# A change to a kernel

A Trainium2 kernel in raw Bass. Each change is traced through the code before it is run; then its result is given, and at the end why.

## The inputs

From the reference program:

~~~python
D_MODEL = 1024
BATCH = 1
SEQ = 512
DEPTH = 1
DEC_BATCH = 1
DEC_SEQ = 64
PAST_LEN = 128
CHUNK = 64
H_M = 4
HD_M = 128
D_M = H_M * HD_M
CONV_W = 4
H_FOX = 8
HD_FOX = 64
D_FOX = H_FOX * HD_FOX
FOX_BLOCK = 128
H_MEM = 4
HD_MEM = 128
D_MEM = H_MEM * HD_MEM
N_MEM = 256
N_BRANCH = 3
SPLIT_SIZES = (D_M, D_M, D_M, D_M, H_M, H_M, D_FOX, D_FOX, D_FOX, H_FOX, D_MEM, N_BRANCH * D_MODEL)
N_IN = 4 * D_M + 2 * H_M + 3 * D_FOX + H_FOX + D_MEM + N_BRANCH * D_MODEL
PEER_HEADS = 8
PEER_DQ = 256
N_KEYS = 128
N_EXPERTS = N_KEYS * N_KEYS
PEER_TOPK = 16
PEER_BLOCK = 256
EPS = 1e-6
kernel_name = 'hybrid_mlstm_fox_peer_stream'
~~~

The reference program's inputs, by name, type and shape:

~~~text
x_prompt: float32 [1, 512, 1024]
x_sample: float32 [1, 64, 1024]
mem_prompt: float32 [1, 256, 1024]
cache_fox_k: float32 [1, 1, 128, 8, 64]
cache_fox_v: float32 [1, 1, 128, 8, 64]
cache_fox_lf: float32 [1, 1, 128, 8]
state_mlstm_c: float32 [1, 1, 4, 128, 128]
state_mlstm_n: float32 [1, 1, 4, 128]
state_mlstm_m: float32 [1, 1, 4]
state_conv: float32 [1, 1, 3, 1024]
cache_mem_k: float32 [1, 1, 256, 4, 128]
cache_mem_v: float32 [1, 1, 256, 4, 128]
norm_mix: float32 [1, 1024]
w_in: float32 [1, 1024, 7184]
conv_w: float32 [1, 4, 1024]
conv_b: float32 [1, 1024]
b_m_i: float32 [1, 4]
b_m_f: float32 [1, 4]
norm_m_head: float32 [1, 512]
b_fox_f: float32 [1, 8]
norm_mem: float32 [1, 1024]
w_mem_kv: float32 [1, 1024, 1024]
w_up_m: float32 [1, 512, 1024]
w_up_f: float32 [1, 512, 1024]
w_up_c: float32 [1, 512, 1024]
w_out: float32 [1, 1024, 1024]
norm_ffn: float32 [1, 1024]
peer_wq: float32 [1, 1024, 2048]
peer_keys: float32 [1, 8, 2, 128, 128]
peer_u: float32 [1, 16384, 1024]
peer_v: float32 [1, 16384, 1024]
norm_final: float32 [1024]
~~~

## The kernel

This version passes the check below. Parts that the changes do not touch are left out, as marked.

~~~python
from contextlib import ExitStack
import concourse.bass as bass
from concourse import mybir
F32 = mybir.dt.float32
BF16 = mybir.dt.bfloat16
U32 = mybir.dt.uint32
ALU = mybir.AluOpType
ACT = mybir.ActivationFunctionType
AX = mybir.AxisListType
P = 128
D = 1024
KT = D // P
TP, TS = 512, 64
T = TP + TS
HALF = T // 2
NTT = 5
NMEM = 256
PAST = 128
HM, HF, HC = 4, 8, 4
# ... lines 20 to 22 left out
NPH = 8
NKEY = 128
TOPK = 16
NHC = NPH * 2
NCH = 128
GRP = 4
NG = NCH // GRP
# ... lines 30 to 39 left out
N_PROJ, N_GATE = 16, N_JP * 2 * NB
# ... lines 41 to 43 left out
U_PEER = U_WQ + NHC
U_V = U_PEER + NCH
RAW, RING = 4, 8
MQ, MK, FQ, FK, CQ, MO = 0, 4, 8, 12, 16, 20
FILL_SLOTS = [MO + k for k in range(4)] + [FQ + k for k in range(12)]
PRE_TILES = 4
FV_BANKS = {2: 0, 3: 1, 0: 4, 1: 5}
# ... lines 51 to 54 left out
LEAD = 6
GATE_SLOTS = 8
C_MIX, C_FFN, C_FIN, C_MEM, C_HEAD, C_CW, C_CB, C_ZB, C_IB = 0, 8, 16, 24, 32, 36, 68, 76, 77
N_PAR = 78
NSP = P
TD = T - NSP
NST = TOPK * NPH
NX = 16
TDX = TD - NX
XHALF = NX
N_XG = P // 2 // NX
RG = 6
NFT = 4
HP = P // 2
LH = NPH // 2
BODY = RING
# ... lines 71 to 81 stand in the diff
DVE_FIRST = 4
NBK = 6
LOADS_X = 100
X_DOT, X_GELU, X_COMB = 4, 64, 72
FIRST_W = {5: (0,), 6: (1,), 7: (2, 3)}
# ... lines 87 to 92 left out
def extras_before(c, first):
    return min(max((c - first + 1) // 2, 0), NX)
# ... lines 95 to 100 left out
def attention_items():
    items = [("fox", 2 * hp + hh, qi) for hp in range(HF // 2) for qi in range(NTT) for hh in range(2)]
    return items + [("mem", h, qi) for h in range(HC) for qi in range(NTT)]
# ... lines 104 to 111 left out
def out_index(i):
    nf = HF * NTT
    return i // 2 if i < nf else nf // 2 + i - nf
def norms_before(t):
# ... lines 116 to 119 left out
    h, first = (t - PRE_TILES) // 3, (t - PRE_TILES) % 3 == 0
    return max(h - 1, 0) if first else h
# ... lines 122 to 125 left out
def gate_pieces(i):
    n, first, total = (HF + HC) * NTT, 6 * N_PROJ + LEAD, 6 * N_GATE - LEAD
    return range(first + total * i // n, first + total * (i + 1) // n)
def gate_halves(i):
    return [p // 3 for p in gate_pieces(i) if p % 3 == 2]
def row_chunk(s):
# ... lines 132 to 142 left out
    during = N_STEP * DOTS_TWO // 2
    if d < during:
        return J_G * BODY + 2 + d * 2 * BODY // (DOTS_TWO * G_BODY)
# ... lines 146 to 150 left out
def program(nc, a, o):
    ctx = ExitStack()
    with ctx:
# ... lines 154 to 165 left out
        def sem(name):
            return ctx.enter_context(nc.semaphore(name))
        ps = ctx.enter_context(nc.psum_tensor("ps", [P, 8, 512], F32))
        xT = sb("xT", [P, KT, T], F32)
# ... lines 170 to 175 left out
        par = sb("par", [P, N_PAR], F32)
        ones = sb("ones", [P, P], F32)
        ident = sb("ident", [P, P], F32)
# ... lines 179 to 187 left out
        rx = sb("rx", [P, 2, NTT], F32)
        tails = sb("tails", [P, 2, KT, 3], F32)
        tot = sb("tot", [P, 2, NTT], F32)
        rT = sb("rT", [P, 2, NFT + 1], F32)
        ARENA = used[0]
# ... lines 193 to 201 left out
        mv = sb("mv", [P, NTT, 512], F32)
        fv = sb("fv", [P, NTT, 512], F32)
# ... lines 204 to 226 left out
        cS = sb("cS", [P, NTT, HM], F32)
# ... lines 228 to 245 left out
        GSB = P * TBLK * 4
# ... lines 247 to 276 left out
        hot1 = sb("hot1", [P, 2, GT // 2, P, 2], BF16)
        hot2 = sb("hot2", [P, 2, GT // 2, P, 2], BF16)
        hot_hi = sb("hot_hi", [P, 2, GT // 2, P, 2], BF16)
        hot_lo = sb("hot_lo", [P, 2, GT // 2, P, 2], BF16)
# ... lines 281 to 283 left out
        rowf = sb("rowf", [P, NST], F32)
        rowi = sb("rowi", [P, NST], U32)
        dots = place("dots", causal_at, [P, NST], F32)
        acts = place("acts", identb_at, [P, NST], F32)
        share = sb("share", [P, NST], F32)
        wsp = sb("wsp", [P, NST], F32)
        hb = sb("hb", [P, 2, TD], F32)
# ... lines 291 to 297 left out
        sel = sb("sel", [P, NX], F32)
        assert used[0] <= nc.sbuf_usable_end, used[0] - nc.sbuf_usable_end
        used[0] = LATE
        W_hi = sb("W_hi", [P, RING, TD], BF16)
        W_lo = sb("W_lo", [P, RING, TD], BF16)
        Gb = [sb("Gb0", [P, NBK, GRP, TBLK], F32)]
        Hb = [sb("Hb0", [P, GRP, TD], F32)]
        wb = sb("wb", [P, 2, TD], F32)
        assert used[0] <= HOT_END
        fin_y = place("fin_y", ARENA, [P, KT, T], F32)
        fin_sq = place("fin_sq", ARENA + GSB, [P, KT, T], F32)
        used[0] = ACT_HI
        Gb.append(sb("Gb1", [P, NBK, GRP, TBLK], F32))
        Hb.append(sb("Hb1", [P, GRP, TD], F32))
        accS = sb("accS", [P, D], F32)
        assert used[0] <= ACT_HI + 2 * KT * T * 2
        gd = nc.dram_tensor("gd", (NBK, P, NCH, TBLK), F32, kind="Internal").ap()
        hd = nc.dram_tensor("hd", (NG, P, GRP, TD), F32, kind="Internal").ap()
        gz = nc.dram_tensor("gz", (N_GATE, P, T), F32, kind="Internal").ap()
        raw_loaded = [sem(f"raw_loaded{i}") for i in range(RAW)]
        hi_ready, lo_ready, unit_used = sem("hi_ready"), sem("lo_ready"), sem("unit_used")
# ... lines 319 to 321 left out
        n_sq, n_add, n_ssq, n_rms, n_inv = sem("n_sq"), sem("n_add"), sem("n_ssq"), sem("n_rms"), sem("n_inv")
        n_scaled, n_hi, n_lo = sem("n_scaled"), sem("n_hi"), sem("n_lo")
# ... lines 324 to 349 left out
        v_ready, acc_done = sem("v_ready"), sem("acc_done")
        half_kept, tok_turned, rows_known = sem("half_kept"), sem("tok_turned"), sem("rows_known")
        rows_in = [sem(f"rows_in{i}") for i in range(RG)]
        dot_done, acts_done, wsp_done = sem("dot_done"), sem("acts_done"), sem("wsp_done")
        comb_done, sp_ready = sem("comb_done"), sem("sp_ready")
        r2_spread, r2_kept, xr_ready, h_scaled, h_hi, h_lo = (
            sem("r2_spread"), sem("r2_kept"), sem("xr_ready"), sem("h_scaled"), sem("h_hi"), sem("h_lo"))
        x_hi, x_lo, r0_spread, r0_kept = sem("x_hi"), sem("x_lo"), sem("r0_spread"), sem("r0_kept")
# ... lines 358 to 364 stand in the diff
        def _(sp):
            def load(src, slot, first, need):
                if not first:
                    sp.wait_ge(lo_ready, need)
                sp.dma_start(raw[:, slot, :], src).then_inc(raw_loaded[slot], 16)
            sp.dma_start(par[:, :], a["par"]).then_inc(par_in, 16)
            sp.wait_ge(x_in[2], 16)
            for n in range(2, RAW):
                load(a["units"][n], n, True, 0)
            sp.dma_start(mem_x[:, :, :], a["memT"]).then_inc(mem_in, 16)
            with sp.Fori(1, U_PEER // RAW) as i:
# ... lines 376 to 379 left out
            with sp.Fori(0, NCH // RAW) as i:
                for k in range(RAW):
                    load(a["u_units"][i * RAW + k], (U_PEER + k) % RAW, False, i * RAW + (U_PEER + k - RAW + 1))
            for k in range(GRP):
                load(a["v_units"][k], (U_V + k) % RAW, False, U_V + k - RAW + 1)
            def load_gh(g, pg, need):
                if need is not None:
                    sp.wait_ge(w_mul, need)
                sp.dma_start(Gb[pg][:, :, :, :].rearrange("e b c t -> e b (c t)"),
                             gd[:, :, bass.ds(g * GRP, GRP), :].rearrange("b e c t -> e b (c t)")).then_inc(gh_in[pg], 16)
                sp.dma_start(Hb[pg][:, :, :].rearrange("e c t -> e (c t)"),
                             hd[bass.ds(g, 1)].rearrange("o e c t -> (o e) (c t)")).then_inc(gh_in[pg], 16)
            def load_group(g, pg):
                load_gh(g, pg, (g - 1) * GRP)
                for k in range(GRP):
                    load(a["v_units"][g * GRP + k], (U_V + k) % RAW, False, g * GRP + (U_V + k - RAW + 1))
            for b in range(2):
                sp.wait_ge(b_written[b], NBK // 2 * PIECES * 16)
            sp.wait_ge(b_evac, N_STEP)
            for b in range(2):
                sp.wait_ge(h_written[b], 8 * (NCH - 2 * GRP))
            load_gh(0, 0, None)
            for k in range(GRP, 2 * GRP):
                load(a["v_units"][k], (U_V + k) % RAW, False, U_V + k - RAW + 1)
            sp.wait_ge(unit_used, U_V)
            load_gh(1, 1, None)
            with sp.Fori(0, (NG - 4) // 2) as i:
                for b in range(2):
                    load_group(i * 2 + 2 + b, b)
            for b in range(2):
# ... lines 410 to 419 stand in the diff
            pool.memset(ident[:, :], 0.0).then_inc(filled, 1)
            pool.memset(identb[:, :], 0.0).then_inc(filled, 1)
            pool.memset(causal[:, :], 1.0).then_inc(filled, 1)
            pool.memset(maskneg[:, :], 0.0).then_inc(filled, 1)
            pool.memset(epsb[:, :], EPS).then_inc(consts, 1)
# ... lines 425 to 429 left out
            for m in (ident, identb):
# ... lines 431 to 436 left out
            def low_half(n, k):
                pool.wait_ge(hi_ready, n + 1)
                pool.tensor_tensor(w_lo[:, k % RING, :], raw[:, k % RAW, :], w_hi[:, k % RING, :],
                                   ALU.subtract).then_inc(lo_ready, 1)
            def scaled_row(k):
                pool.wait_ge(r2_kept, 1)
                pool.tensor_tensor(proj[:, 8 + k, :], xT[:, k, :], wk[:, 1, :], ALU.mult).then_inc(xr_ready, 1)
            def scaled_low(k):
                pool.wait_ge(h_hi, k + 1)
                pool.wait_ge(h_scaled, k + 1)
                pool.tensor_tensor(act_lo[:, k, 0:TD], proj[:, 8 + k, 0:TD], act_hi[:, k, 0:TD], ALU.subtract).then_inc(h_lo, 1)
            pool.wait_ge(lo_ready, DVE_FIRST)
            pool.wait_ge(n_add, 2 * (KT - 1))
            for n in range(DVE_FIRST, RING):
                low_half(n, n)
            with pool.Fori(1, U_WQ // RING) as i:
# ... lines 453 to 461 left out
            def fetch(s, table, free=None, index=None):
                if free is not None:
                    pool.wait_ge(*free)
                pool.indirect_dma_start(out=rows[:, s % RG, :], out_offset=None, in_=table,
                                        in_offset=bass.IndirectOffsetOnAxis(ap=rowi[:, s:s + 1] if index is None else index, axis=0))\
# ... lines 467 to 473 stand in the diff
                        pool.wait_ge(rows_known, 1)
                    fetch(s, a["u_rows"], (dot_done, s - RG + 1) if s >= RG else None)
                if LOADS_X <= c < LOADS_X + 2 * N_XG:
                    half, g = divmod(c - LOADS_X, N_XG)
                    pool.wait_ge(x_known, 2)
                    at, to = half * HP + HP - NX, half * HP + g * NX
                    pool.dma_start(xin[to:to + NX, :, :], xpair[at:at + NX, :, g * NX:(g + 1) * NX]).then_inc(x_moved, 16)
            def fetch_v(n, table, index):
                fetch(NST + n, table, (comb_done, n - RG + 1) if n >= RG else (dot_done, NST + n - RG + 1), index)
            for c in range(NCH):
                fetch_v(n_main(c), v_rows, rowi[:, c:c + 1])
                i = (c - X_DOT) // 2
                if c == X_DOT + 2 * i and 0 <= i < NX:
                    if i == 0:
                        pool.wait_ge(rowx_known, 1)
                    fetch_v(n_dot(i), a["u_rows"], rowx[:, i:i + 1])
# ... lines 490 to 495 stand in the diff
                rows = slice(i * KT // 4, (i + 1) * KT // 4)
                act.dma_start(xT[:, rows, :], a["xT"][:, rows, :]).then_inc(x_in[i], 16)
                if i == 0:
                    act.dma_start(raw[:, 0, :], a["units"][0]).then_inc(raw_loaded[0], 16)
            act.dma_start(raw[:, 1, :], a["units"][1]).then_inc(raw_loaded[1], 16)
            def load_small():
# ... lines 502 to 506 left out
                act.dma_start(m0b[:, :], a["m0"].broadcast_to((P, HM))).then_inc(small_in, 16)
# ... lines 508 to 511 left out
            def square(x, sq, ready=None, tiles=range(KT)):
                for k in tiles:
                    if ready:
                        act.wait_ge(*ready(k))
                    act.activation(sq[:, k, :], x[:, k, :], ACT.Square).then_inc(n_sq, 1)
# ... lines 517 to 520 left out
            def high(i, h, hi):
                for k in range(KT):
                    act.wait_ge(n_scaled, KT * i + k + 1)
                    act.activation(hi[:, k, :], h[:, k, :], ACT.Copy).then_inc(n_hi, 1)
            def high_half(n, k, load_count=None):
                act.wait_ge(raw_loaded[k % RAW], load_count)
                act.activation(w_hi[:, k % RING, :], raw[:, k % RAW, :], ACT.Copy).then_inc(hi_ready, 1)
# ... lines 528 to 534 left out
            for k in range(KT):
                act.wait_ge(x_in[k // (KT // 4)], 16)
                act.activation(raw_hi[:, k, :], xT[:, k, :], ACT.Copy, scale=par[:, C_MIX + k:C_MIX + k + 1]).then_inc(x_hi, 1)
                if k == 1:
                    high_unit(0)
            for n in range(1, 4):
                high_unit(n)
                square(xT, mix_sq, None, range((0, 0, 3, 6)[n], (0, 3, 6, 8)[n]))
# ... lines 543 to 546 left out
            root(0, rx[:, 0, :], ps[:, 6, 0:NTT])
# ... lines 548 to 550 left out
            act.activation(wk[:, 1, :], ps[:, 6:8, :].rearrange("p a b -> p (a b)")[:, 0:T], ACT.Copy).then_inc(r0_kept, 1)
# ... lines 552 to 567 left out
            for q in range(N_MEMK):
                act.wait_ge(unit_used, U_MEMK + q + 1)
                act.activation(mkT[:, q, :], ps[:, 2 + q % 2, 0:NMEM], ACT.Copy).then_inc(memk_evac, 1)
# ... lines 571 to 577 left out
            act.activation(mvN[:, :, :], ps[:, 4:6, :], ACT.Copy).then_inc(nat_evac, 1)
# ... lines 579 to 588 left out
            for first, buf, convs in ((U_MV, mv, (3, 4)), (U_FV, fv, (5, 6, 7))):
                if buf is fv:
                    gate_rows()
                for k in range(4):
                    high_unit(first + k + RING)
                    if k < len(convs):
                        silu(convs[k])
                for t in (2, 3, 0, 1):
                    bank = 4 + t if buf is mv else FV_BANKS[t]
                    act.activation(buf[:, t, :], ps[:, bank, :], ACT.Copy).then_inc(nat_evac, 1)
                act.activation(buf[0:TS, 4, :], ps[0:TS, 2 if buf is mv else 3, :], ACT.Copy).then_inc(nat_evac, 1)
# ... lines 600 to 603 left out
            def fill_out(x):
# ... lines 605 to 619 left out
                act.activation(dst, ps[:, 6 + half, 0:HALF], ACT.Copy).then_inc(fill_evac, 1)
# ... lines 621 to 644 left out
            def head_high(h):
                act.wait_ge(nb_dve, N_NB * h + 4)
                act.activation(proj_b[:, MO + h, 0, :], proj[:, MK + h, :], ACT.Copy).then_inc(nb_hi, 1)
# ... lines 648 to 689 left out
            def copy_turned(i):
# ... lines 691 to 696 left out
                if qi < 4:
                    act.activation(dst[:, 0:nb * P], ps[:, 2 + i % 2, 0:nb * P], ACT.Copy).then_inc(a_pt, 1)
                elif kind == "mem":
                    act.activation(dst.rearrange("p (b t) -> p b t", b=4)[:, 0:2, 0:TS],
                                   ps[:, 2 + i % 2, :].rearrange("p (b t) -> p b t", b=4)[:, 0:2, 0:TS],
                                   ACT.Copy).then_inc(a_pt, 1)
                else:
                    act.activation(dst[:, 0:TS], ps[:, 2 + i % 2, 0:TS], ACT.Copy)
                    act.activation(dst[0:TS, P:P + TS], ps[0:TS, 2 + i % 2, P:P + TS], ACT.Copy).then_inc(a_pt, 1)
            def out_high(i):
# ... lines 707 to 713 left out
                act.activation(proj_b[:, slot, 0, qi * P:qi * P + n], ps[:, 4 + out_index(i) % 2, 0:n],
                               ACT.Copy).then_inc(a_oh, 1)
# ... lines 716 to 721 left out
            for i in range(len(items)):
# ... lines 723 to 738 left out
                if i == HF * NTT + 6:
                    act.wait_ge(early_out, 5 * 16)
                    act.wait_ge(a_pv, HF * NTT)
# ... lines 742 to 752 left out
            def merged_high(j):
                act.wait_ge(g_acc, merged_count(j))
                act.activation(mg_hi[:, j, :], proj[:, acc_slot(j), :], ACT.Copy).then_inc(g_mhi, 1)
# ... lines 756 to 772 left out
            def out_high(k):
                act.wait_ge(x2_ready, k + 1)
                act.activation(xg_hi[:, k, :], xT[:, k, :], ACT.Copy, scale=par[:, C_FFN + k:C_FFN + k + 1]).then_inc(n_hi, 1)
                square(xT, proj[:, 0:KT, :], None, [k])
# ... lines 777 to 783 left out
            def keep_half(q):
                at = slice(q // (NHC // 2) * HP, (q // (NHC // 2) + 1) * HP)
                act.wait_ge(s_ready, q + 1)
                act.activation(S3[at, q % (NHC // 2), :], ps[at, 5 + 2 * (q % 2), 0:NKEY], ACT.Copy).then_inc(half_kept, 1)
            for q in range(NHC):
# ... lines 789 to 792 left out
                act.activation(qr[:, q % 2, :].rearrange("p (a b) -> p a b", a=2),
                               ps[:, 2 * (q % 2):2 * (q % 2) + 2, 0:HALF], ACT.Copy).then_inc(q_evac, 1)
                if q == 1:
                    act.wait_ge(r2_spread, 1)
                    act.activation(wk[:, 1, :], ps[:, 6:8, :].rearrange("p a b -> p (a b)")[:, 0:T], ACT.Copy).then_inc(r2_kept, 1)
                high_unit(n + RING)
                k = q - 3
                if 0 <= k < KT:
                    act.wait_ge(xr_ready, k + 1)
                    g = par[:, C_FFN + k:C_FFN + k + 1]
                    act.activation(act_hi[:, k, 0:TD], proj[:, 8 + k, 0:TD], ACT.Copy, scale=g).then_inc(h_hi, 1)
                    act.wait_ge(h_hi, k + 1)
                    act.activation(proj[:, 8 + k, :], proj[:, 8 + k, :], ACT.Copy, scale=g).then_inc(h_scaled, 1)
            for q in range(NHC - 2, NHC):
                keep_half(q)
            def chunk(j, k, first=False):
                act.wait_ge(unit_used, j * BODY + (U_PEER + k + 1))
                if not (first and k < 2):
                    act.wait_ge(h_written[k % 2], j * (16 * BODY // 2) + 16 * (k // 2))
                act.activation(hb[:, k % 2, 0:TDX], ps[:, k % 2, 0:TDX], ACT.Gelu_apprx_tanh).then_inc(gelu_done, 1)
# ... lines 813 to 816 left out
            def write_piece(blk, b, piece, evacuated):
                rows = slice(piece * (NCH // PIECES), (piece + 1) * (NCH // PIECES))
# ... lines 819 to 821 left out
            def two_bodies(it, first=False, last=False):
                for b in range(2):
                    for k in range(BODY):
                        chunk(it * 2 + (J_G + b), k)
                        if first and b == 0 and k == 1:
# ... lines 827 to 833 stand in the diff
                                           ps[:, 2 + 2 * (s % 2):4 + 2 * (s % 2), :].rearrange("p a (u k) -> p (a u) k", k=P),
                                           ACT.Copy).then_inc(b_evac, 1)
                        if b == 1 and not last:
                            write_piece(it * 2, 0, k, it * (2 * G_BODY) + G_BODY)
                        if b == 0 and not first:
                            write_piece(it * 2 - 1, 1, k, it * (2 * G_BODY))
            act.wait_ge(h_scaled, KT)
            act.activation(x_rep[:, :].rearrange("p (x q t) -> p x q t", x=KT, t=NX),
                           proj[:, 8:8 + KT, TDX:TD].unsqueeze(2).broadcast_to((P, KT, P // NX, NX)), ACT.Copy).then_inc(x_kept, 1)
            act.activation(hb[:, :, TDX:TD], ident[:, 0:2 * NX].rearrange("p (a b) -> p a b", a=2), ACT.Copy)
            for k in range(BODY):
                chunk(0, k, first=True)
            act.wait_ge(x_turned, 1)
            act.activation(x_rep[:, :], ps[:, 2:4, :].rearrange("p a b -> p (a b)"), ACT.Copy).then_inc(x_kept, 1)
            with act.Fori(1, J_G - 1) as j:
# ... lines 849 to 857 left out
            two_bodies(0, first=True)
            with act.Fori(1, NBK // 2) as it:
                two_bodies(it)
            two_bodies(NBK // 2, last=True)
            def w_high(c, slot):
                act.wait_ge(w_mul, c + 1)
                act.activation(W_hi[:, slot, :], wb[:, slot % 2, :], ACT.Copy).then_inc(w_hi_done, 1)
            for k in range(BODY):
                chunk(J_END, k)
            for k in range(BODY):
                chunk(J_END + 1, k)
                if k == 3:
                    act.wait_ge(dot_done, NST)
# ... lines 871 to 875 left out
            def v_body(i):
                for k in range(RING):
                    act.wait_ge(unit_used, i * RING + (U_V - RING + k + 1))
                    high_half(None, U_V + k, i * (16 * RING // RAW) + 16 * ((U_V + k) // RAW + 1))
                    w_high(i * RING + (k - 2), (k - 2) % RING)
            with act.Fori(1, X_GELU // RING) as i:
                v_body(i)
            act.wait_ge(comb_done, n_dot(NX - 1) + 1)
            act.activation(xtab[:, 1, :], xtab[:, 0, :], ACT.Gelu_apprx_tanh).then_inc(x_acts, 1)
            with act.Fori(X_GELU // RING, NCH // RING) as i:
                v_body(i)
            for c in range(NCH - 2, NCH):
# ... lines 888 to 893 stand in the diff
                dve.wait_ge(n_rms, i + 1)
                dve.reciprocal(rs, rs).then_inc(n_inv, 1)
                dve.wait_ge(n_inv, i + 1)
                scaled(i, x, col, rs, h, hi, lo)
            def scaled(i, x, col, rs, h, hi, lo, beside=lambda k: None):
                for k in range(KT + 1):
                    beside(k)
                    if k < KT:
                        dve.scalar_tensor_tensor(out=h[:, k, :], in0=x[:, k, :], scalar=par[:, col + k:col + k + 1],
                                                 in1=rs, op0=ALU.mult, op1=ALU.mult).then_inc(n_scaled, 1)
# ... lines 904 to 906 left out
            def add_square(i, k, sq):
                dve.wait_ge(n_sq, KT * i + k + 1)
                if k > 1:
                    dve.wait_ge(n_add, (KT - 1) * i + k - 1)
                dve.tensor_tensor(sq[:, 0, :], sq[:, 0, :], sq[:, k, :], ALU.add).then_inc(n_add, 1)
            def first_low(n):
                dve.wait_ge(hi_ready, n + 1)
                dve.tensor_tensor(w_lo[:, n, :], raw[:, n, :], w_hi[:, n, :], ALU.subtract).then_inc(lo_ready, 1)
            dve.wait_ge(par_in, 16)
            for k in range(KT):
                dve.wait_ge(x_hi, k + 1)
                dve.scalar_tensor_tensor(out=raw_lo[:, k, :], in0=xT[:, k, :], scalar=par[:, C_MIX + k:C_MIX + k + 1],
# ... lines 919 to 937 left out
            scaled(0, xT, C_MIX, ps[:, 6:8, :].rearrange("p a b -> p (a b)")[:, 0:T], mix_h, act_hi, act_lo,
# ... lines 939 to 957 left out
            for c in range(KT):
                y = wk[:, 3 + c % 2, :]
                w = [par[:, C_CW + 8 * j + c:C_CW + 8 * j + c + 1] for j in range(4)]
                if c >= 2:
                    dve.wait_ge(conv_done, c - 1)
                dve.tensor_scalar(y, proj[:, c, :], w[3], par[:, C_CB + c:C_CB + c + 1], ALU.mult,
                                  ALU.add).then_inc(conv_step, 1)
                step += 1
                for j in range(1, 4):
# ... lines 967 to 969 left out
                    last = dve.scalar_tensor_tensor(out=y[:, TP:T], in0=xs[:, c, 3 - j:3 - j + TS], scalar=w[3 - j],
# ... lines 971 to 973 left out
                if c == 0:
                    dve.wait_ge(unit_used, U_SMALL + 1)
                    row(dve.tensor_scalar(two(zrow[:, :]), ps[0:40, 0:2, 0:HALF], par[0:40, C_ZB:C_ZB + 1], None,
                                          ALU.add), False)
                    row(dve.tensor_scalar(two(c_row[:, :]), ps[64:68, 0:2, 0:HALF], par[64:68, C_IB:C_IB + 1], None,
# ... lines 979 to 982 left out
            for lo_, hi_ in ((0, TP), (TP, T)):
                row(dve.tensor_tensor_scan(m_row[:, lo_:hi_], ones[0:4, 0:1].broadcast_to((4, hi_ - lo_)),
# ... lines 985 to 992 left out
            row(dve.tensor_tensor_scan(cum[32:40, 0:TP], ones[32:40, 0:1].broadcast_to((8, TP)), lsig[32:40, 0:TP],
                                       0.0, ALU.mult, ALU.add), False)
            row(dve.tensor_tensor_scan(wk[32:40, 2, 0:192], ones[32:40, 0:1].broadcast_to((8, 192)),
# ... lines 996 to 1023 left out
            def head_scale(h):
                out = proj[:, MK + h, :]
                dve.wait_ge(nb_dve, N_NB * h + 2)
                dve.scalar_tensor_tensor(out=out, in0=out, scalar=par[:, C_HEAD + h:C_HEAD + h + 1],
# ... lines 1028 to 1036 left out
            def split_cum(part):
# ... lines 1038 to 1047 left out
                if part < 2:
                    step(dve.tensor_tensor(rest, rest, work, ALU.subtract))
                    row_ = (96, 64)[part]
# ... lines 1051 to 1244 left out
            dve.tensor_copy(iota2[:, :, :], iota[:, :].unsqueeze(2).broadcast_to((P, P, 2)))
            def pairs_of(i, n, vals, idx, topf_, abf_, eq_):
# ... lines 1247 to 1249 left out
                firsts = lists[:, :, 0, :].unsqueeze(3).broadcast_to((P, n, TOPK, TOPK))
                seconds = lists[:, :, 1, :].unsqueeze(2).broadcast_to((P, n, TOPK, TOPK))
                places = abf_[:, :, :, :].rearrange("p c k h -> p c (k h)").unsqueeze(2).broadcast_to((P, 2, TOPK, size))
                ramp = iota16[:, :, 0:size].unsqueeze(1).broadcast_to((P, 2, TOPK, size))
                keys_ = topf_[:, :, :, :].rearrange("p c a h -> p (c a) h").unsqueeze(2).broadcast_to((P, 2 * TOPK, TOPK, n))
# ... lines 1255 to 1266 left out
                step2(dve.tensor_tensor(trip[:, 2, out].rearrange("p (k h) -> p h k", h=n), best[:, 0:n, :],
                                        best[:, 0:n, 0:1].broadcast_to((P, n, TOPK)), ALU.subtract))
# ... lines 1269 to 1277 left out
            dve.scalar_tensor_tensor(out=rowf[:, :], in0=trip[:, 0, 0:NST], scalar=float(NKEY), in1=trip[:, 1, 0:NST],
# ... lines 1279 to 1303 left out
            for sums3, w3 in shares:
                for i in range(w3.shape[1]):
                    ins = dve.tensor_tensor(w3[:, i, :, :], w3[:, i, :, :],
                                            sums3[:, 1, i, :].unsqueeze(2).broadcast_to(w3[:, i, :, :].shape), ALU.mult)
            ins.then_inc(soft, 1)
            dve.wait_ge(soft, 4)
            dve.tensor_copy(share[:, :], trip[:, 2, 0:NST])
# ... lines 1311 to 1313 left out
            dve.tensor_reduce(sel[:, :], ident[:, :].rearrange("p (q t) -> p t q", t=NX), AX.X, ALU.add).then_inc(x_sel, 1)
            for x in range(DOTS_WAIT):
                dot(NFT * DOTS_EARLY + x)
            for c in range(2):
                dve.wait_ge(tk_turned, c + 1)
                dve.tensor_copy(pair[:, c, 0:TD], ps[:, 2 + c, 0:TD])
            dve.wait_ge(tk_turned, 3)
            dve.tensor_copy(pair[:, 2, 0:TD], ps[:, 4, 0:TD]).then_inc(soft, 1)
            dve.wait_ge(soft, 5)
            dve.tensor_tensor(pair[:, 3, 0:TD], ps[:, 4, 0:TD], pair[:, 2, 0:TD], ALU.subtract).then_inc(paired, 1)
            dve.wait_ge(paired, 1)
            lanes = iota2[:, :, :].unsqueeze(1).broadcast_to((P, GT // 2, P, 2))
            def one_hots(s):
                c = s % 2
                def of(row):
                    cols = pair[:, row, s * GT:(s + 1) * GT]
                    return cols.rearrange("p (g u) -> p g u", u=2).unsqueeze(2).broadcast_to((P, GT // 2, P, 2))
# ... lines 1331 to 1336 left out
                dve.tensor_tensor(hot_lo[:, c, :, :, :], hot1[:, c, :, :, :], of(3), ALU.mult).then_inc(b_hot, 1)
            done = NFT * DOTS_EARLY + DOTS_WAIT
            for i in range(N_STEP):
                one_hots(i)
                for s in range(done + i * DOTS_TWO // 2, done + (i + 1) * DOTS_TWO // 2):
# ... lines 1342 to 1355 stand in the diff
            dve.wait_ge(acts_done, 1)
            dve.tensor_tensor(wsp[:, :], acts[:, :], share[:, :], ALU.mult).then_inc(wsp_done, 1)
            dve.wait_ge(wsp_done, 1)
            def row_of(n):
                if n:
                    dve.wait_ge(comb_done, n)
                at = (NST + n) % RG
                dve.wait_ge(rows_in[at], 16 * ((NST + n) // RG + 1))
                return rows[:, at, :]
            def combine(s):
# ... lines 1366 to 1369 left out
                else:
                    dve.wait_ge(unit_used, U_V)
# ... lines 1372 to 1393 left out
            for c in range(NCH):
                g, k = c // GRP, c % GRP
                if k == 0:
                    dve.wait_ge(gh_in[g % 2], 32 * (g // 2 + 1))
                if c >= 2:
                    dve.wait_ge(w_lo_done, c - 1)
                if c == 0:
                    dve.wait_ge(b_evac, N_STEP)
# ... lines 1402 to 1408 stand in the diff
                combine(c)
                i = (c - X_DOT) // 2
                if c == X_DOT + 2 * i and 0 <= i < NX:
                    x_dot(i)
                i = (c - X_COMB) // 2
                if c == X_COMB + 2 * i and 0 <= i < NX:
                    x_combine(i)
            w_low(NCH - 1)
            for d in range(KT):
                dve.wait_ge(v_ready, d + 1)
                dve.tensor_tensor(xT[:, d, 0:TDX], ps[:, d, 0:TDX], xT[:, d, 0:TDX], ALU.add).then_inc(acc_done, 1)
                if d == 3:
                    dve.wait_ge(sp_ready, 1)
                    dve.tensor_tensor(xT[:, :, TDX:TD], ps[:, 2, 0:KT * NX].rearrange("p (a b) -> p a b", a=KT),
                                      xT[:, :, TDX:TD], ALU.add).then_inc(acc_done, 1)
                    for x in range(2):
                        dve.tensor_tensor(xT[:, 4 * x:4 * x + 4, TD:T], ps[:, x, :].rearrange("p (a b) -> p a b", a=4),
                                          xT[:, 4 * x:4 * x + 4, TD:T], ALU.add).then_inc(acc_done, 1)
                for k in FIN_ADDS.get(d, ()):
                    add_square(3, k, fin_sq)
# ... lines 1429 to 1435 stand in the diff
        @block.tensor
        def _(pe):
            def sums(i, sq, out, n):
                pe.wait_ge(n_add, (KT - 1) * (i + 1))
                for half in range(len(out)):
                    last = pe.matmul(out[half], ones[:, :], sq[:, 0, half * n:(half + 1) * n], start=True, stop=True)
                last.then_inc(n_ssq, 1)
            def tile(slot, rhs_hi, rhs_lo, bank, kts=KT, width=P, c0_=0, n=HALF, halves=2, ready=None, split=n_lo, beside=()):
                for k in range(kts):
                    for at, do in beside:
                        if at == k:
# ... lines 1447 to 1450 left out
                    for w, x in ((w_hi, rhs_hi), (w_hi, rhs_lo), (w_lo, rhs_hi)):
                        for half in range(halves):
                            last = pe.matmul(ps[:, bank + half, 0:n], w[:, slot, col:col + P],
# ... lines 1454 to 1457 left out
            def natural(first, u, hi, lo, frames, banks, freed=None):
                n = first + u
                pe.wait_ge(lo_ready, n + 1)
                for i, ((f0, nf), bank) in enumerate(zip(frames, banks)):
                    if freed and u == 0 and freed[i]:
                        pe.wait_ge(nat_evac, freed[i])
                    for k2 in range(2):
                        k = 2 * u + k2
                        for x, w in ((hi, w_hi), (lo, w_hi), (hi, w_lo)):
                            last = pe.matmul(ps[0:nf, bank, :], x[:, k, f0:f0 + nf],
# ... lines 1468 to 1475 left out
            def x_sums():
                pe.wait_ge(n_add, KT - 1)
                for t, t0 in enumerate(spots):
                    last = pe.matmul(ps[:, 6, t:t + 1], mix_sq[:, 0, t0:t0 + P], ones[:, 0:1], start=True, stop=True)
                last.then_inc(n_ssq, 1)
            def x_rows():
                pe.wait_ge(n_inv, 1)
                pe.wait_ge(n_rms, 2)
                for t in range(4):
                    pe.matmul(row0[:, t * P:(t + 1) * P], rx[:, 1, t:t + 1].broadcast_to((P, P)), ident[:, :], start=True,
                              stop=True)
                pe.matmul(row0[:, TP:T], rx[TS:P, 1, 4:5].broadcast_to((P - TS, P)), ident[TS:P, TS:P], start=True,
# ... lines 1488 to 1490 left out
            def first_tile():
# ... lines 1492 to 1498 left out
                pe.wait_ge(lo_ready, 1)
# ... lines 1500 to 1505 left out
            for k in range(1, N_T):
                pe.wait_ge(lo_ready, U_T + k + 1)
# ... lines 1508 to 1512 left out
            pe.wait_ge(lo_ready, U_SMALL + 1)
# ... lines 1514 to 1517 left out
            for q in range(N_MEMK):
                pe.wait_ge(lo_ready, U_MEMK + q + 1)
# ... lines 1520 to 1532 left out
            def fill(p):
                f, part = p // 3, p % 3
                n, half = U_FILL + f // 2, f % 2
                if part == 0:
                    pe.wait_ge(lo_ready, n + 1)
# ... lines 1538 to 1548 left out
            def turn_rows():
                pe.wait_ge(row_dve, 8)
                pe.wait_ge(nat_evac, 6)
                for t in range(NTT):
                    n = P if t < 4 else TS
                    last = pe.transpose(ps[0:n, 2, 4 * t:4 * t + 4], c_row[:, t * P:t * P + n], ident[0:4, 0:4])
# ... lines 1555 to 1559 left out
            def head_sums(h):
                pe.wait_ge(nb_sq, h + 1)
                for half in range(2):
                    pe.wait_ge(fill_evac, norm_index(h) + half - 1)
                    pe.matmul(ps[:, 6 + half, 0:HALF], ones[:, :], wk[:, 4, half * HALF:(half + 1) * HALF],
# ... lines 1565 to 1571 left out
            for h in range(HM):
# ... lines 1573 to 1597 left out
                for j in range(5):
                    pe.wait_ge(m_sw, 5 * h + j + 1)
                    if j < 4:
                        sw = wk[:, j % 2, 0:TP - P * j]
                        pe.matmul(ps[:, 4, P * j:TP], mv[:, j, P * h:P * (h + 1)], sw, start=(j == 0), stop=(j == 3))
                        pe.matmul(ps[:, 5, P * j:TP], ones[:, :], sw, start=(j == 0), stop=(j == 3)).then_inc(m_acc, 1)
# ... lines 1604 to 1619 left out
                pe.transpose(ps[0:TS, 2, 0:P], kT[:, TP:T], ident[:, :]).then_inc(m_kt, 1)
# ... lines 1621 to 1630 left out
                pe.matmul(ps[:, 2, 384:385], wk[0:TS, 1, 0:P], ones[0:TS, 0:1], start=True, stop=True).then_inc(m_st, 1)
# ... lines 1632 to 1654 left out
            def att_values(i):
# ... lines 1656 to 1661 left out
                for b, (s0, ns) in enumerate(blocks):
                    last = pe.transpose(ps[0:ns, 2 + i % 2, b * P:b * P + n], wk[0:n, i % 2, s0:s0 + ns], ident[0:n, 0:n])
# ... lines 1664 to 1703 left out
            pe.wait_ge(a_ol, HF * NTT // 2 + HC * NTT)
            pe.wait_ge(fill_evac, 2 * (N_PROJ + N_GATE + HM))
            pe.wait_ge(nb_dve, N_NB * HM)
            for u in range(N_JP * NB):
                n, s0 = U_MERGE + u, branch_slot[u % NB]
                pe.wait_ge(lo_ready, n + 1)
# ... lines 1710 to 1717 left out
            for j in range(KT):
                n = U_OUT + j
                pe.wait_ge(lo_ready, n + 1)
# ... lines 1721 to 1724 left out
            def key_scores(q):
# ... lines 1726 to 1729 left out
                for t in range(NFT):
                    c0_ = (t - 1) * P if t else TD
                    pe.matmul(ps[:, 4 + 2 * (q % 2), t * P:(t + 1) * P], qr[:, q % 2, c0_:c0_ + P], keys[:, q, :],
                              start=True, stop=True)
                at = slice(q // (NHC // 2) * HP, (q // (NHC // 2) + 1) * HP)
                last = pe.matmul(ps[at, 5 + 2 * (q % 2), 0:NKEY], qr[:, q % 2, TD - HP:TD], keys[:, q, :], start=True, stop=True)
                last.then_inc(s_ready, 1)
            def token_sums():
                pe.wait_ge(n_add, (KT - 1) * 3)
                sq = proj[:, 0, :]
                for t in range(NFT):
                    c0_ = (t - 1) * P if t else TD
                    pe.matmul(ps[:, 6, t:t + 1], sq[:, c0_:c0_ + P], ones[:, 0:1], start=True, stop=True)
                for b in range(2):
                    last = pe.matmul(ps[b * HP:(b + 1) * HP, 6, NFT:NFT + 1], sq[:, TD - HP:TD], ones[:, 0:1], start=True, stop=True)
                last.then_inc(n_ssq, 1)
            def token_rows():
                pe.wait_ge(n_inv, 3)
                for t in range(1, NFT):
                    pe.matmul(ps[:, 6, (t - 1) * P:t * P], rT[:, 1, t:t + 1].broadcast_to((P, P)), ident[:, :], start=True, stop=True)
                pe.matmul(ps[:, 6, TD - HP:TD], rT[0:HP, 1, NFT:NFT + 1].broadcast_to((HP, P)), ident[0:HP, 0:HP], start=True, stop=True)
                pe.matmul(ps[:, 6, TD:TP], rT[:, 1, 0:1].broadcast_to((P, P)), ident[:, 0:TP - TD], start=True, stop=True)
                pe.matmul(ps[:, 7, 0:TS], rT[:, 1, 0:1].broadcast_to((P, P)), ident[:, TP - TD:P], start=True,
# ... lines 1753 to 1755 left out
            for q in range(NHC):
                n = U_WQ + q
                pe.wait_ge(lo_ready, n + 1)
# ... lines 1759 to 1773 left out
            def chunk(j, k, first=False):
                pe.wait_ge(lo_ready, j * BODY + (U_PEER + k + 1))
                if not (first and k < 2):
                    pe.wait_ge(gelu_done, j * BODY + (k - 1))
                tile((U_PEER + k) % RING, a_hi, a_lo, k % 2, n=TDX, halves=1).then_inc(unit_used, 1)
            def g_step(it, b, k, first=False):
                s = b * G_BODY + k - 1
                e = s % 2
                pe.wait_ge(b_hot, it * (2 * G_BODY) + (s + 1))
                if not (first and s < 2):
                    pe.wait_ge(b_evac, it * (2 * G_BODY) + (s - 1))
                for u in range(GT):
                    out = ps[:, 2 + 2 * e + u // 4, u % 4 * P:(u % 4 + 1) * P]
                    turned = hot2[:, e, u // 2, :, u % 2]
# ... lines 1788 to 1798 stand in the diff
            pe.wait_ge(tk1, 4 * NHC)
            pe.wait_ge(h_scaled, KT)
            for x in range(KT):
                last = pe.transpose(ps[:, 6 + x // 4, x % 4 * P:(x % 4 + 1) * P], proj[:, 8 + x, TD:T], ident[:, :])
            last.then_inc(tok_turned, 1)
            pe.wait_ge(x_kept, 1)
            for x in range(KT):
                last = pe.transpose(ps[:, 2 + x // 4, x % 4 * P:(x % 4 + 1) * P], x_rep[:, x * P:(x + 1) * P], ident[:, :])
            last.then_inc(x_turned, 1)
            with pe.Fori(1, J_G) as j:
# ... lines 1809 to 1811 left out
            pe.wait_ge(x_kept, 2)
            for c in range(3):
                for t in range(NFT - 1):
                    pe.transpose(ps[:, 2 + c, t * P:(t + 1) * P], trip[:, c, (t + 1) * P:(t + 2) * P], ident[:, :])
                for x in range(2):
                    at = slice(x * HP, (x + 1) * HP)
# ... lines 1818 to 1825 stand in the diff
            pe.wait_ge(b_evac, N_STEP)
            pe.wait_ge(dot_done, NST)
            pe.wait_ge(gelu_done, NCH)
            def peer_v(c, k, first=False):
                pe.wait_ge(lo_ready, c + (U_V + 1))
                pe.wait_ge(w_lo_done, c + 1)
                slot = (U_V + k) % RING
                for d in range(KT):
                    for w, x in ((w_hi, W_hi), (w_hi, W_lo), (w_lo, W_hi)):
                        ins = pe.matmul(ps[:, d, 0:TDX], w[:, slot, d * P:(d + 1) * P], x[:, k, 0:TDX],
                                        start=(first and w is w_hi and x is W_hi), stop=False)
                ins.then_inc(unit_used, 1)
            for k in range(RING):
                peer_v(k, k, first=(k == 0))
            with pe.Fori(1, NCH // RING - 1) as i:
                for k in range(RING):
                    peer_v(i * RING + k, k)
            for k in range(RING - V_LAST):
                peer_v(NCH - RING + k, k)
            pe.wait_ge(lo_ready, U_V + NCH)
            pe.wait_ge(w_lo_done, NCH)
            for d in range(KT):
                for k in range(RING - V_LAST, RING):
                    slot = (U_V + k) % RING
                    for w, x in ((w_hi, W_hi), (w_hi, W_lo), (w_lo, W_hi)):
                        ins = pe.matmul(ps[:, d, 0:TDX], w[:, slot, d * P:(d + 1) * P], x[:, k, 0:TDX], start=False,
                                        stop=(k == RING - 1 and w is w_lo))
                ins.then_inc(v_ready, 1)
                if d == 3:
                    pe.wait_ge(comb_done, NST + 2 * NX)
                    pe.wait_ge(x_sel, 1)
                    pe.wait_ge(acc_done, 3)
                    for e in range(KT):
                        pe.matmul(ps[:, 2, e * NX:(e + 1) * NX], accX[:, e * P:(e + 1) * P], sel[:, :], start=True, stop=True)
                    for e in range(KT):
# ... lines 1861 to 1870 stand in the diff
            pe.wait_ge(n_inv, 4)
            for t in range(4):
                pe.matmul(row_[:, t * P:(t + 1) * P], tot[:, 1, t:t + 1].broadcast_to((P, P)), ident[:, :], start=True, stop=True)
            pe.matmul(row_[:, TP:T], tot[TS:P, 1, 4:5].broadcast_to((P - TS, P)), ident[TS:P, TS:P], start=True,
                      stop=True).then_inc(r_spread, 1)
_OUTS = {
    "y": (P, KT, T), "fk": (P, 4, T), "fv_p": (P, 4, 512), "fv_s": (TS, 512), "lf_p": (8, TP), "lf_s": (8, TS),
    "cn_p": (P, HM, P + 1), "m_p": (HM, 1), "conv_p": (P, KT, 3), "memk": (P, HC, NMEM),
    "memv": (P, 2, 512), "cn_s": (P, HM, P + 1), "m_s": (HM, 1), "conv_s": (P, KT, 3),
}
def kernel(**x):
    import numpy as np
    import concourse.bacc as bacc
# ... lines 1884 to 1912 left out
    par = np.zeros((P, N_PAR), f32)
    for col, name in ((C_MIX, "norm_mix"), (C_FFN, "norm_ffn"), (C_FIN, "norm_final"), (C_MEM, "norm_mem")):
        par[:, col:col + KT] = channels(x[name].reshape(-1))
    par[:, C_HEAD:C_HEAD + HM] = channels(x["norm_m_head"][0])
    par[:, C_CW:C_CW + 32] = x["conv_w"][0].reshape(4, KT, P).transpose(2, 0, 1).reshape(P, 32)
    par[:, C_CB:C_CB + KT] = channels(x["conv_b"][0])
    par[0:HM, C_ZB], par[32:32 + HF, C_ZB], par[64:64 + HM, C_IB] = x["b_m_f"][0], x["b_fox_f"][0], x["b_m_i"][0]
    ins = {
        "units": units,
        "u_units": x["peer_u"][0].reshape(NCH, P, KT, P).transpose(0, 3, 2, 1).reshape(NCH, P, 1024),
        "v_units": x["peer_v"][0].reshape(NCH, P, D),
        "u_rows": x["peer_u"][0],
        "par": par,
        "xT": channels(np.concatenate([x["x_prompt"][0], x["x_sample"][0]]).T),
# ... lines 1927 to 1964 left out
~~~

## The check

Each version is built for the chip and then run in the instruction-level simulator with its race detector on. The run must end, and the outputs must be finite and agree with the reference within bounds. A version can fail by a data race, a semaphore race, a deadlock, NaN or inf, wrong values, a read of memory that it has not written, or a refusal by the build. The simulator fills memory that was never written with NaN and refuses most reads of bytes that still belong to an earlier tile.

## Change 1, to the kernel above

~~~diff
--- before.py
+++ after.py
@@ -71,11 +71,14 @@
 J_G = 6
 GT = 8
 V_LAST = 4
-FIN_ADDS = {4: (1,), 5: (2, 3), 6: (4, 5), 7: (6, 7)}
+FIN_ADDS = {4: (1,), 5: (2, 3), 6: (4, 5)}
+FIN_POOL = 2
 G_BODY = 7
 TBLK = GT * G_BODY
 NBLK = TD // TBLK
-N_STEP = TD // GT
+G_LAST = G_BODY - NX // GT
+N_STEP = TDX // GT
+N_VLOW = 4
 J_END = J_G + NBLK
 PIECES = 8
 N_TK = 16
@@ -358,7 +361,8 @@
         x_turned, x_kept, x_known, x_moved, rowx_known = (sem("x_turned"), sem("x_kept"), sem("x_known"), sem("x_moved"),
                                                           sem("rowx_known"))
         x_acts, x_sel, x_wsp = sem("x_acts"), sem("x_sel"), sem("x_wsp")
-        y_out, r_spread = sem("y_out"), sem("r_spread")
+        y_out, r_spread, p_gain, p_scaled, row_kept = (
+            sem("y_out"), sem("r_spread"), sem("p_gain"), sem("p_scaled"), sem("row_kept"))
         items = attention_items()
         block = ctx.enter_context(nc.Block())
         @block.sync
@@ -410,10 +414,15 @@
                 sp.wait_ge(h_written[b], 8 * NCH)
             for g in range(NG - 2, NG):
                 load_group(g, g % 2)
-            for k in range(0, KT, 2):
-                sp.wait_ge(n_scaled, 2 * KT + k + 2)
-                sp.dma_start(o["y"][:, k:k + 2, :], fin_y[:, k:k + 2, :]).then_inc(y_out, 16)
-            sp.wait_ge(y_out, KT // 2 * 16)
+            for k in range(KT - FIN_POOL):
+                sp.wait_ge(n_scaled, 2 * KT + k + 1)
+                sp.dma_start(o["y"][:, k:k + 1, :], fin_y[:, k:k + 1, :]).then_inc(y_out, 16)
+                if k in (2, 4):
+                    i = k // 2 - 1
+                    at = KT - FIN_POOL + i
+                    sp.wait_ge(p_scaled, i + 1)
+                    sp.dma_start(o["y"][:, at:at + 1, :], fin_y[:, at:at + 1, :]).then_inc(y_out, 16)
+            sp.wait_ge(y_out, KT * 16)
         @block.gpsimd
         def _(pool):
             pool.memset(ones[:, :], 1.0).then_inc(consts, 1)
@@ -467,7 +476,7 @@
                     .then_inc(rows_in[s % RG], 16)
             v_rows = a["v_units"].rearrange("c e d -> (c e) d")
             for c in range(NCH):
-                if c + RING < NCH:
+                if c + RING < NCH + N_VLOW:
                     low_half(U_PEER + RING + c, U_PEER + RING + c)
                 for s in [s for s in range(NST) if row_chunk(s) == c]:
                     if s == 0:
@@ -490,6 +499,13 @@
                 i = (c - X_COMB) // 2
                 if c == X_COMB + 2 * i and 0 <= i < NX:
                     fetch_v(n_comb(i), v_rows, rowx[:, i:i + 1])
+            pool.wait_ge(acc_done, 10)
+            for k in range(KT - FIN_POOL, KT):
+                pool.tensor_scalar(fin_y[:, k, :], xT[:, k, :], par[:, C_FIN + k:C_FIN + k + 1], None, ALU.mult).then_inc(p_gain, 1)
+            pool.wait_ge(p_gain, FIN_POOL)
+            pool.wait_ge(row_kept, 1)
+            for k in range(KT - FIN_POOL, KT):
+                pool.tensor_tensor(fin_y[:, k, :], fin_y[:, k, :], fin_sq[:, 1, :], ALU.mult).then_inc(p_scaled, 1)
         @block.scalar
         def _(act):
             for i in range(4):
@@ -827,7 +843,7 @@
                             act.wait_ge(paired, 1)
                         if k == 1 and not first:
                             act.wait_ge(b_written[b], it * (PIECES * 16))
-                        if k:
+                        if k and not (last and b == 1 and k > G_LAST):
                             s, at = b * G_BODY + k - 1, (k - 1) * GT
                             act.wait_ge(b_prod, it * (2 * G_BODY) + (s + 1))
                             act.activation(gsb[:, b, :, at:at + GT].rearrange("p k u -> p u k"),
@@ -888,6 +904,8 @@
                 w_high(c, c % RING)
             square(xT, fin_sq, lambda k: (acc_done, 6 if k < 4 else k + 4))
             root(3, tot[:, 0, :], ps[:, 0:NTT, 0:1].rearrange("p a b -> p (a b)"))
+            act.wait_ge(r_spread, 1)
+            act.activation(fin_sq[:, 1, :], ps[:, 5:7, :].rearrange("p a b -> p (a b)")[:, 0:T], ACT.Copy).then_inc(row_kept, 1)
         @block.vector
         def _(dve):
             def norm(i, x, col, rs, h, hi, lo):
@@ -1342,14 +1360,12 @@
                     dot(s)
             def unit_low(c):
                 dve.wait_ge(hi_ready, U_V + c + 1)
-                if c == 0:
-                    dve.wait_ge(lo_ready, U_V)
+                if c == N_VLOW:
+                    dve.wait_ge(lo_ready, U_V + N_VLOW)
                 dve.tensor_tensor(w_lo[:, (U_V + c) % RING, :], raw[:, (U_V + c) % RAW, :], w_hi[:, (U_V + c) % RING, :],
                                   ALU.subtract).then_inc(lo_ready, 1)
             for s in range(done + N_STEP * DOTS_TWO // 2, NST):
                 dot(s)
-                if s in (NST - 6, NST - 3):
-                    unit_low((s - (NST - 6)) // 3)
             dve.wait_ge(b_prod, N_STEP)
             dve.wait_ge(x_moved, 2 * N_XG * 16)
             dve.tensor_copy(rowx[:, :], xin[:, 0, :]).then_inc(rowx_known, 1)
@@ -1402,7 +1418,7 @@
                 out, h = (t.rearrange("p (b t) -> p b t", b=NBLK) for t in (wb[:, c % 2, :], Hb[g % 2][:, k, :]))
                 dve.tensor_tensor(out[:, 0:NBK, :], h[:, 0:NBK, :], Gb[g % 2][:, :, k, :], ALU.mult)
                 dve.tensor_tensor(out[:, NBK:NBLK, :], h[:, NBK:NBLK, :], gsb[:, :, c, :], ALU.mult).then_inc(w_mul, 1)
-                if c + 2 < NCH:
+                if N_VLOW <= c + 2 < NCH:
                     unit_low(c + 2)
                 if c:
                     w_low(c - 1)
@@ -1429,7 +1445,7 @@
             dve.wait_ge(n_rms, 4)
             dve.reciprocal(tot[:, 1, :], tot[:, 0, :]).then_inc(n_inv, 1)
             dve.wait_ge(r_spread, 1)
-            for k in range(KT):
+            for k in range(KT - FIN_POOL):
                 dve.scalar_tensor_tensor(out=fin_y[:, k, :], in0=xT[:, k, :], scalar=par[:, C_FIN + k:C_FIN + k + 1],
                                          in1=ps[:, 5:7, :].rearrange("p a b -> p (a b)")[:, 0:T],
                                          op0=ALU.mult, op1=ALU.mult).then_inc(n_scaled, 1)
@@ -1788,11 +1804,11 @@
                     pe.matmul(out, turned, hot_hi[:, e, u // 2, :, u % 2], start=True, stop=False)
                     last = pe.matmul(out, turned, hot_lo[:, e, u // 2, :, u % 2], start=False, stop=True)
                 last.then_inc(b_prod, 1)
-            def two_bodies(it, first=False):
+            def two_bodies(it, first=False, last=False):
                 for b in range(2):
                     for k in range(BODY):
                         chunk(it * 2 + (J_G + b), k)
-                        if k:
+                        if k and not (last and b == 1 and k > G_LAST):
                             g_step(it, b, k, first)
             for k in range(BODY):
                 chunk(0, k, first=True)
@@ -1818,8 +1834,9 @@
                     last = pe.matmul(ps[at, 2 + c, TD - HP:TD], trip[at, c, NFT * P:T], ident[at, at], start=True, stop=True)
                 last.then_inc(tk_turned, 1)
             two_bodies(0, first=True)
-            with pe.Fori(1, NBLK // 2) as it:
+            with pe.Fori(1, NBLK // 2 - 1) as it:
                 two_bodies(it)
+            two_bodies(NBLK // 2 - 1, last=True)
             with pe.Fori(J_END, NCH // BODY) as j:
                 for k in range(BODY):
                     chunk(j, k)
@@ -1861,10 +1878,13 @@
                         ins = pe.transpose(ps[:, e // 4, e % 4 * P:(e % 4 + 1) * P], accS[:, e * P:(e + 1) * P], ident[:, :])
                     ins.then_inc(sp_ready, 1)
             pe.wait_ge(acc_done, 8)
-            pe.wait_ge(n_add, (KT - 1) * 4)
-            for t in range(NTT):
-                t0 = min(t * P, T - P)
-                last = pe.matmul(ps[:, t, 0:1], fin_sq[:, 0, t0:t0 + P], ones[:, 0:1], start=True, stop=True)
+            pe.wait_ge(n_add, (KT - 1) * 3 + KT - 3)
+            for k in (0, KT - 2, KT - 1):
+                if k:
+                    pe.wait_ge(n_sq, KT * 3 + k + 1)
+                for t in range(NTT):
+                    t0 = min(t * P, T - P)
+                    last = pe.matmul(ps[:, t, 0:1], fin_sq[:, k, t0:t0 + P], ones[:, 0:1], start=(k == 0), stop=(k == KT - 1))
             last.then_inc(n_ssq, 1)
             row_ = ps[:, 5:7, :].rearrange("p a b -> p (a b)")
             pe.wait_ge(acc_done, 10)
~~~

### Trace

1. Hunks in order.
- Constants: `FIN_ADDS` loses `7: (6, 7)`; `FIN_POOL`, `G_LAST` and `N_VLOW` are new; `N_STEP` becomes `TDX // GT`.
- Semaphores `p_gain`, `p_scaled`, `row_kept` are added.
- SP stores `y` one row at a time, rows 6 and 7 on `p_scaled`, and ends on `y_out`.
- Pool makes low halves up to `NCH + N_VLOW`, and gets a tail that writes `fin_y` rows 6 and 7 from `xT`, `par` and `fin_sq[:, 1, :]`.
- ACT skips evacuations after `G_LAST` in the last body, and copies PSUM banks 5 and 6 into `fin_sq[:, 1, :]`.
- DVE drops `unit_low(0..3)`, and scales six rows only.
- PE skips the same steps, peels the last `two_bodies`, and sums `fin_sq` rows 0, 6, 7 into banks 0 to 4.

2. Step counts. TD = 576 - 128 = 448 and TDX = 432, so `N_STEP` goes from 56 to 54. `G_LAST` = 7 - 16 // 8 = 5. Eight blocks of 7 steps with the last cut to k = 1..5 give 54. PE runs it = 0, the loop 1..2, and it = 3 with `last=True`. ACT runs 0, the loop 1..2, and `two_bodies(NBK // 2, last=True)`, which is 3. `b_hot`, `b_prod` and `b_evac` all end at 54, which is what the `N_STEP` waits ask. The counts agree.

3. Do the skipped columns leave unwritten bytes? `gsb[:, 1, :, 40:56]` is not written for block 7, but it was written for blocks 1, 3 and 5, so it holds finite old values. They reach columns 432..447 of `wb` and of `W_hi`. PE reads `x[:, k, 0:TDX]`, so these columns are never used by the printed matmuls. No NaN and no wrong value follows.

4. Low halves of the V units. Pool's c now runs to 123, and unit `U_PEER + RING + 123` = U_PEER + 131 = U_V + 3. Each waits `hi_ready, n + 1`. DVE starts with `unit_low(4)` at c = 2, behind `dve.wait_ge(lo_ready, U_V + N_VLOW)`. Could the two incrementers of `lo_ready` mix? Pool's last increment takes it to U_V + 4, and DVE waits for exactly that. They are handed over cleanly. The ACT lines that make `hi_ready` for these units are left out (813 to 816); `v_body` starts at i = 1 with unit U_V + 8, which fits units 0..7 being made in the chunks. No cycle is shown.

5. Dots. The loop `for s in range(done + N_STEP * DOTS_TWO // 2, NST)` picks up what two fewer one-hot steps leave, so all NST dots run. `row_chunk` uses the same `N_STEP`; its other lines are left out.

6. The sum of squares. Adds 1, 2, 3, 4, 5 leave `n_add` at 21 + 5 = 26, and PE waits for `(KT - 1) * 3 + KT - 3` = 26. Row 0 holds squares 0..5. Rows 6 and 7 wait for `n_sq` 31 and 32. Each t has its own bank 0..4, with `start` at k = 0 only and `stop` at k = 7. Three matmuls per bank accumulate in one group, and no other group shares the bank. The sum is complete.

7. Counting `acc_done` on DVE: d = 0, 1, 2, 3 give 1..4; inside d == 3 the `xT[:, :, TDX:TD]` add gives 5 and the two `TD:T` adds give 6 and 7; d = 4, 5, 6, 7 give 8, 9, 10, 11. ACT's `6 if k < 4 else k + 4` agrees: row 7 is ready at 11. PE's 8 frees banks 0..4, and its 10 frees banks 5 and 6.

8. The Pool tail. `pool.wait_ge(acc_done, 10)` is followed by `tensor_scalar` over `xT[:, 6, :]` and `xT[:, 7, :]`. Is row 7 final at 10? Row 6 was written by the tenth increment, so it is. Row 7, columns 0..431, is written by the add of d = 7, whose increment is the eleventh. That add itself waits for `v_ready` 8, which PE gives after another set of 12 matmuls.

9. Could something else order Pool's row 7 read behind it? Between the wait and that read there is only the row 6 operation on the same engine, with no further wait. The later waits `p_gain` and `row_kept` come after the read. `row_kept` does imply that d = 7 is finished, through `n_sq` 32, the root, `n_inv` and `r_spread`, but it guards only the second multiply. So Pool's read of `xT[:, 7, 0:432]` and DVE's write of those bytes are unordered. This is a data race on every schedule. If Pool wins, row 7 also misses its last addition.

10. `fin_y` and `fin_sq` bytes. `fin_y` takes 8 * 576 * 4 = 18432 bytes from ARENA, and GSB is 28672, so they do not overlap. `fin_sq[:, 1, :]` was last read by add 1, which precedes `n_ssq` 4 through `n_add` 26, and so precedes `r_spread` and ACT's overwrite. The Pool operands are all SBUF, with fp32 and a [P, 1] scalar, which is legal. That placement closes.

11. Banks 5 and 6 after `r_spread`. ACT reads `ps[:, 5:7, :]` for the copy, while DVE reads the same in `scalar_tensor_tensor` for rows 0..5. Both are released by `wait_ge(r_spread, 1)` and neither waits for the other. The Trainium skill's page "PSUM — Partial Sum Buffer" states that a ScalarE read and a VectorE read of one bank and quadrant at once raise `PSUM_COLLISION`, reads against reads included. This is a second unordered pair, of the same class, and it comes later.

12. SP's stores. DVE raises `n_scaled` six times, and k = 0..5 wait for 2 * KT + 1 .. + 6. Rows 6 and 7 wait for `p_scaled` 1 and 2. Eight stores give 128, and `y_out` is awaited at KT * 16 = 128. Nothing hangs here.

13. Weighing. The step, sum and hand-over counts close. The first fault met is the Pool read of `xT` row 7 at `acc_done` 10 where 11 is needed; the shared read of banks 5 and 6 follows. Both are unordered accesses to one memory, so the forecast is a report by the race detector before any value is compared.

Verdict before the run: it fails with a data race (chance of passing: 3 in 100).

### Result

The version failed with a data race.

~~~text
RaceCondition: Single-core race (core 0)
WRITE(xT_49) without proper synchronization with prior op READ(xT_49) which is Pool instruction #561, but this WRITE is only synchronized with Pool instructions through #399.
Prior Instruction I-2043 :  PL TensorScalarPtr out=[dt.float32@fin_y_165_set+4032:[[4608, 128], [1, 576]]] in=[dt.float32@xT_49_set+4032:[[4608, 128], [1, 576]], dt.float32@par_55_set+23:[[78, 128], [1, 1]]] op0=AluOpType.mult reverse0=False op1=AluOpType.bypass reverse1=False apply_transpose=False is_tensor_scalar_addr=False is_scalar_tensor_tensor=False is_tensor_tensor_scan=False negate_second_output=False  update:S[p_gain]++1
Current Instruction I-9216 : DVE TensorTensor wait:S[v_ready]>=8 out=[dt.float32@xT_49_set+4032:[[4608, 128], [1, 432]]] in=[dt.float32@ps_set+3584:[[4096, 128], [1, 432]], dt.float32@xT_49_set+4032:[[4608, 128], [1, 432]]] op=AluOpType.add  update:S[acc_done]++1
~~~

## Trying a fix

Steps 8 and 9 found it: I-2043, Pool #561, reads xT at +4032 = 7 * 576, row 7, after `acc_done` 10; I-9216, behind `v_ready` 8, writes it and makes 11. Each row needs `k + 4`. Step 11's unordered reads of banks 5 and 6 are mended too.

~~~diff
--- before.py
+++ after.py
@@ -500,6 +500,6 @@
                 if c == X_COMB + 2 * i and 0 <= i < NX:
                     fetch_v(n_comb(i), v_rows, rowx[:, i:i + 1])
-            pool.wait_ge(acc_done, 10)
             for k in range(KT - FIN_POOL, KT):
+                pool.wait_ge(acc_done, k + 4)
                 pool.tensor_scalar(fin_y[:, k, :], xT[:, k, :], par[:, C_FIN + k:C_FIN + k + 1], None, ALU.mult).then_inc(p_gain, 1)
             pool.wait_ge(p_gain, FIN_POOL)
@@ -1446,4 +1446,5 @@
             dve.reciprocal(tot[:, 1, :], tot[:, 0, :]).then_inc(n_inv, 1)
             dve.wait_ge(r_spread, 1)
+            dve.wait_ge(row_kept, 1)
             for k in range(KT - FIN_POOL):
                 dve.scalar_tensor_tensor(out=fin_y[:, k, :], in0=xT[:, k, :], scalar=par[:, C_FIN + k:C_FIN + k + 1],
~~~

Pool now waits for 10 before row 6 and 11 before row 7, the increments of the adds of d = 6 and d = 7, and DVE reaches 11 without Pool. The wait on `row_kept` puts DVE's PSUM reads behind ACT's copy, which needs only `r_spread`, so no cycle forms. The remaining risk is a second fault in the moved low halves or the shortened steps, whose left-out lines cannot be recounted. Chance of passing: 86 in 100.

The patched version passed the check.

The run confirms that the patched version passes in the simulator; it was not run on a chip. The waits on `acc_done` cure the fault and keep row 6 able to start at 10. The `row_kept` wait was not tested alone, so its need is not proven; it gives up the overlap of ACT's copy with DVE's scaling. "DVE reaches 11 without Pool" is too wide: DVE waits for Pool's earlier `lo_ready` counts, only not for its tail.

## Why change 1 failed

The rule is that engines run in parallel and are ordered only by semaphores, as the Trainium skill's architecture page states. Before the change DVE itself made both the adds and the final scaling, and Pool did not read these rows there. A chip can be harmed: if Pool reads first, row 7 of `y` lacks the last addend. How often is not run.

The trace in hindsight. The forecast was right. Steps 7 to 9 decided it, and they hold.

Step 11's finding, ACT and DVE both reading banks 5 and 6 after `r_spread` 1, is not settled by the message, which names only `xT`. Its words "of the same class" are not right: two reads are no data race, since neither changes a byte, and the hazard is a collision on the bank. A collision on a chip is likely, by the skill's PSUM page. The patched version lacks the pair: DVE also waits for `row_kept` 1, so its reads follow ACT's copy. A version with the `acc_done` repair alone was not run.

Steps 4 and 5 rested partly on left-out lines, the ACT chunk and `row_chunk`; the patched version keeps those parts and passes.

To carry over. When final work on some rows moves to another engine, count the producer's semaphore, before each read, to the increment of the last write to the bytes read. Two engines that read one spread PSUM row need different banks, different quadrants, or an order.
